# A change to a kernel

A Trainium2 kernel in raw Bass. Each change is traced through the code before it is run; then its result is given, and at the end why.

## The inputs

From the reference program:

~~~python
D_MODEL = 1024
BATCH = 1
SEQ = 512
DEPTH = 1
GRID_W = 64
CTX_LEN = 256
GLA_HEADS = 4
GLA_DK = 64
GLA_DV = 128
GLA_KEY = GLA_HEADS * GLA_DK
GLA_VAL = GLA_HEADS * GLA_DV
GLA_RANK = 16
GLA_CHUNK = 64
GATE_NORMALIZER = 16.0
POOL_WINDOWS = (2, 4, 8, 16)
POOL_GROUPS = 4
POOL_CH = 128
POOL_WIDTH = POOL_GROUPS * POOL_CH
N_BRANCHES = 2
N_EXPERTS = 16
D_EXPERT = 1024
EC_CAPACITY = 2
EPS = 1e-6
CTX_COLS = (GLA_KEY, GLA_VAL, GLA_RANK, GLA_RANK)
N_CTX_COLS = GLA_KEY + GLA_VAL + 2 * GLA_RANK
ALL_COLS = (N_CTX_COLS, GLA_KEY, GLA_VAL, POOL_WIDTH, N_BRANCHES * D_MODEL)
D_IN = N_CTX_COLS + GLA_KEY + GLA_VAL + POOL_WIDTH + N_BRANCHES * D_MODEL
DEPTH_2 = 2
HEAD_DIM = 64
ROPE_THETA = 10000.0
NORM_EPS = 1e-6
QUERY_BLOCK = 128
N_MEM = 256
SWA_HEADS = 8
SWA_KV_HEADS = 2
SWA_WINDOW = 128
NSA_HEADS = 8
NSA_KV_GROUPS = 2
NSA_CMP_BLOCK = 32
NSA_CMP_STRIDE = 16
NSA_SEL_BLOCK = 64
NSA_N_SEL = 16
NSA_WINDOW = 512
NSA_FORCE_BONUS = 1e4
MLA_HEADS = 8
N_BRANCH = 3
def setup_inputs(seed=0):
    out = dict(first_inputs(seed))
    for name, value in second_inputs(seed + 1).items():
        if name != "x":
            out[name + "_2"] = value
    return out
def setup_inputs(seed=0):
    import zlib
    import numpy as np
    out = dict(_drawn_inputs(seed))
    spreads = {}
    factors = {'ctx': 2.72,
     'c_ctx': 3.761,
     'norm1_g': 6.382,
     'norm2_g': 7.023,
     'b_decay': 6.935,
     'gla_norm_g': 8.0,
     'swa_sinks_2': 5.187,
     'nsa_pe_k_2': 8.0,
     'nsa_pe_v_2': 2.712,
     'mla_q_norm_2': 4.65,
     'mla_kv_norm_2': 2.802,
     'norm_xattn_2': 3.425}
    for name, (base, spread) in spreads.items():
        noise = np.random.default_rng([zlib.crc32(name.encode()), seed]).standard_normal(out[name].shape)
        drawn = base * np.exp(spread * noise) if base else spread * noise
        out[name] = jnp.asarray(drawn.astype(out[name].dtype))
    for name, factor in factors.items():
        out[name] = (out[name] * factor).astype(out[name].dtype)
    return out
~~~

## The kernel

This version passes the check below. Parts that the changes do not touch are left out, as marked.

~~~python
from collections import namedtuple
from contextlib import ExitStack
import concourse.bass as bass
from concourse import mybir
import numpy as np
F32 = mybir.dt.float32
I32 = mybir.dt.int32
U32 = mybir.dt.uint32
ALU = mybir.AluOpType
ACT = mybir.ActivationFunctionType
AX = mybir.AxisListType
P = 128
T, D, CTX, MEM = 512, 1024, 256, 256
# ... lines 14 to 19 left out
HEADS, HD = 8, 64
NCMP = (T - 32) // 16 + 1
CB = 32
# ... lines 23 to 28 left out
RING = 8
# ... lines 30 to 39 left out
SLOTS_ONE, SLOTS_EXPERT, SLOTS_LAYER = slots_of(TILES_ONE), TILES_EXPERT // SLOT, slots_of(TILES_LAYER)
SLOTS_MEM = TILES_MEM // SLOT
MEM_PAIRS = (1, 2, 3, 4)
EXPERT = [entry for pair in range(E // 2) for step in range(6)
# ... lines 44 to 49 left out
def ring_places():
    first = [(SLOTS_ONE + i) % RING for i in range(RING)]
# ... lines 52 to 55 left out
    last, before, count, used = {}, [], [], {}
    for s, p in enumerate(place):
        before.append(last.get(p))
        last[p] = s
# ... lines 60 to 63 left out
def numbered(stages):
    first, n = {}, 0
    for name, count in stages:
        first[name] = n
# ... lines 68 to 104 left out
    for key, nk in ([(("m", 0), KD), ("rms_2", KD), ("rms_f1", KD)]
                    + [((name, l), nk) for l in range(LAYERS)
                       for name, nk in (("mix", KD), ("q", 3), ("kv", 2), ("x", KD), ("f", KD))
                       if l or name != "mix"]
                    + [("final", KD)]):
# ... lines 110 to 114 left out
    at, n = {}, 0
    for name, width in parts:
        at[name] = (n, width)
# ... lines 118 to 141 left out
    add = np.full((TT, P, CB), MASKED / 10, np.float32)
# ... lines 143 to 153 left out
    same = (r[:, None] // CHUNK) == (r[None, :] // CHUNK)
# ... lines 155 to 170 left out
def two_blocks(nc, stream, xT_d, ctxT_d, memT_d, pos_d, cst_d, cs1_d, cse_d, inv_d, pr1_d, pr2_d, out_d):
    ctx = ExitStack()
    with ctx:
# ... lines 174 to 188 left out
        bank = ctx.enter_context(nc.psum_tensor("bank", [P, 8, 512], F32))
# ... lines 190 to 237 left out
        first_parts = Parts(
            xfold=[four(a) for a in (sq[:, :, :].rearrange("p b t -> p (b t)"), oT_tail,
# ... lines 240 to 270 left out
        more = arena[:, ARENA - MORE * SLOT * P:ARENA].rearrange("p (s c) -> p s c", s=MORE)
# ... lines 272 to 277 left out
        Q = carve(4096, "p (m t) -> p m t", m=8)
# ... lines 279 to 285 left out
        probs = carve(3 * 2 * T, "p (b g n) -> p b g n", b=3, g=2)
# ... lines 287 to 292 left out
        cmpb = [carve(32 * NCMP, "p (m g c) -> p m g c", m=16, g=2),
                probs.rearrange("p b g n -> p (b g n)")[:, 0:32 * NCMP].rearrange("p (m g c) -> p m g c", m=16, g=2)]
        cmp_hid = carve(2 * CB, "p (g c) -> p g c", g=2)
        cmp_hid4 = carve(8 * CB, "p (g t c) -> p g t c", g=2, t=4)
        shifted = [K[:, 2:4, :], K[:, 4:6, :]]
        kcmp = carve(CB)
        vcmp = carve(4 * P, "p (t d) -> p t d", t=4)
        nbias = carve(4 * 8, "p (b n) -> p b n", b=4)
        den = carve(4 * 8, "p (b n) -> p b n", b=4)
        rden = carve(4 * 8, "p (b n) -> p b n", b=4)
        xfold = [lat[:, 2 * i:2 * i + 2, :].rearrange("p m t -> p (m t)") for i in range(3)] + [carve(4 * H2)]
        xfold = [a.rearrange("p (k t) -> p k t", k=4) for a in xfold]
        pflat = probs.rearrange("p b g n -> p (b g n)")
# ... lines 306 to 312 left out
        yfold = [a.rearrange("p m t -> p (m t)").rearrange("p (k t) -> p k t", k=4)
                 for a in (K[:, 0:2, :], K[:, 2:4, :], Q[:, 0:2, :], Q[:, 2:4, :])]
        out_sums = [a.rearrange("p (g n) -> p g n", g=2) for a in (V[:, 0:1024], V[:, 1024:2048])]
        out_sums += [rot, pflat[:, 0:1024].rearrange("p (g n) -> p g n", g=2)]
        parts = [first_parts, Parts(xfold, gate_sums, branch_sums, branch4, ofold, oq, yfold, out_sums)]
# ... lines 318 to 320 left out
        cosR, sinR = probs[:, 0, 0, :], probs[:, 0, 1, :]
# ... lines 322 to 336 left out
        def c_(name):
            o, w = CST[name]
            return cst[:, o:o + w]
        def p1(name, i=None):
            o, w = PR1[name]
            return pr1[:, o:o + w] if i is None else pr1[:, o + i:o + i + 1]
        def p2(name, i=None):
            o, w = PR2[name]
            return pr2[:, o:o + w] if i is None else pr2[:, o + i:o + i + 1]
# ... lines 346 to 397 left out
        scored, biased, exped, scaled = sem("scored"), sem("biased"), sem("exped"), sem("scaled")
# ... lines 399 to 424 left out
        out_ready = sem("out_ready")
        class Numbers:
            def __init__(self, first, made_sem, taken_sem, base, shift=0, fixed=None):
                self.first, self.made_sem, self.taken_sem = first, made_sem, taken_sem
                self.base, self.shift, self.fixed = base, shift, fixed or {}
            def no(self, name, t=0):
                return self.first[name] + t
            def bank(self, n):
                return bank[:, self.fixed.get(n, BANK0 + (self.base + n + self.shift) % BANKS), :]
            def wait_made(self, eng, n):
                eng.wait_ge(self.made_sem, self.base + n + 1)
            def wait_taken(self, eng, n):
# ... lines 437 to 451 stand in the diff
                k0 = max(0, qt - 1)
                for t in range(4):
                    pair(0, qt, P * (qt + 1 - k0), "window",
                         [[(Q[r, t, now], K[r, 0, P * k0:P * (qt + 1)]) for r in half]],
                         [[vtok[:, j, r] for j in range(k0, qt + 1)] for r in half],
                         [(r, slice(P * t, P * t + P)) for r in half], sink=t, end=t == 3)
            for qt in reversed(range(TT)):
# ... lines 459 to 467 stand in the diff
                    compressed()
                for t in range(4):
                    for branch in (1, 2):
                        pair(1, qt, P * (qt + 1), "causal",
                             [[(Q[r, 4 + t, now], K[r, branch - 1, 0:P * (qt + 1)]) for r in half]],
# ... lines 473 to 479 stand in the diff
                now = slice(P * qt, P * qt + P)
                for t in range(4):
                    pair(2, qt, P * (qt + 1), "causal",
                         [[(Q[r, t, now], K[r, t, 0:P * (qt + 1)]) for r in half],
# ... lines 484 to 497 stand in the diff
        UNITS = units()
        N_UNITS = len(UNITS)
        SECTION = [[u for u in UNITS if u["sec"] == s] for s in range(4)]
        kv_d = [nc.dram_tensor(f"memory_kv{l}", (P, 2048), F32, kind="Internal").ap() for l in range(LAYERS)]
        block = ctx.enter_context(nc.Block())
        @block.sync
        def _(sp):
            def wait_free(s):
                if s < SLOTS_ONE:
                    sp.wait_ge(slot_read, s + 1)
                    return
                if s >= LAYER_AT[0]:
                    sp.wait_ge(slot_read, s + 1 - 6 * (E // 2) - SLOTS_MEM)
                    return
                kind, q, k = EXPERT[s - SLOTS_ONE]
                if kind == "memory":
# ... lines 514 to 516 left out
                else:
                    pair, step = divmod(q, 6)
                    sp.wait_ge((gate_made, up_made, gate_made, up_made, y_made, y_made)[step],
                               2 * pair + (0, 0, 1, 1, 0, 1)[step] + 1)
            for s in range(SLOTS):
                if BEFORE[s] is not None:
# ... lines 523 to 527 left out
        def _(pe):
# ... lines 529 to 567 left out
            def gemm(n, rhs, nk, width=T, m=P, normed=None):
                b = begin(n)
                for k in range(nk):
                    if normed is not None:
# ... lines 572 to 588 left out
            def ms_sum(key, width=T):
# ... lines 590 to 594 left out
                mm(bank[:, MS_BANK, 0:width], c_("ones"), sq[:, 0, 0:width], True, False, free=False)
                pe.wait_ge(squared, sq0 + nk)
                mm(bank[:, MS_BANK, 0:width], c_("ones"), sq[:, 1, 0:width], False, True).then_inc(ms_made, 1)
            def product(b, lhs, rhs, count, first, told, after=None):
                for k in range(count):
                    ins = mm(b[:, 0:H2], lhs(k), rhs(k), first and k == 0, k == count - 1, loose=True)
                    if after is not None:
                        after(k)
                ins.then_inc(told, 1)
# ... lines 604 to 613 left out
            def merge(e):
                xfold, gate_sums, branch_sums, _, ofold, oq, _, _ = parts[min(e, 1)]
                for i in range(4):
# ... lines 617 to 638 left out
                    product(bank[:, 1, :], sums(1), lambda k: xfold[1][:, k, :], 4, True, mprod_made)
                    if e == 0 and i == 0:
                        pe.wait_ge(o_made, 3)
                    product(bank[:, 2, :], sums(0), lambda k: xfold[0][:, k, :], 4, True, mprod_made)
# ... lines 643 to 660 left out
                    product(bank[:, 1, :], sums(2), lambda k: xfold[2][:, k, :], 4, False, mprod_made)
# ... lines 662 to 673 left out
                    product(bank[:, 1, :], tiles(1, 1), lambda k: xfold[3][:, k, :], 4, False, mprod_made)
# ... lines 675 to 901 left out
            def part(n, ks):
# ... lines 903 to 932 left out
            def intra(s):
                pr, m = s // 4, s % 4
                pe.wait_ge(masked, s + 1)
                for dr in range(2):
                    for i in range(2):
                        hh = 2 * pr + i
# ... lines 939 to 951 left out
            def head_sum(hh):
                if hh:
                    pe.wait_ge(rstd_o, hh)
                pe.wait_ge(o_squared, hh + 1)
                mm(bank[:, MS_BANK, :], c_("ones"), osq[:, hh, :], True, True).then_inc(o_summed, 1)
# ... lines 957 to 1049 left out
            def square_sum(t):
                pe.wait_ge(both_squared, t + 1)
                mm(bank[:, 0, :], c_("ones"), sq[:, t % 2, :], t == 0, t == KD - 1, free=False).then_inc(both_summed, 1)
            def both(b, lhs, told):
                for k in range(8):
# ... lines 1055 to 1057 left out
                    ins.then_inc(slot_read if k < 7 else told, 1)
# ... lines 1059 to 1116 left out
            for l in range(LAYERS):
# ... lines 1118 to 1256 left out
                def mla_taken(kind, i):
                    N[0].wait_taken(pe, no("mla", MLA[kind, i]))
# ... lines 1259 to 1302 left out
            ms_sum("final")
        @block.scalar
        def _(act):
# ... lines 1306 to 1308 left out
            def norm_squares(key, src, width=T, ready=None, tiles=None):
                i, sq0, add0, nk = NORMS[key]
                for k in range(nk) if tiles is None else tiles:
                    if ready is not None:
# ... lines 1313 to 1316 left out
            def norm_root(key, slot_, features, width=T):
                i = NORMS[key][0]
                act.wait_ge(ms_made, i + 1)
                act.activation(rstd[:, slot_, 0:width], bank[:, MS_BANK, 0:width], ACT.Ln, bias=c_("eps"),
                               scale=1.0 / features)
                act.drain()
                act.activation(rstd[:, slot_, 0:width], rstd[:, slot_, 0:width], ACT.Exp, scale=-0.5
# ... lines 1324 to 1330 left out
            act.activation(gboth, gboth, ACT.Exp, scale=0.5).then_inc(gain_made, 1)
# ... lines 1332 to 1335 left out
            for i, (src, width) in enumerate(((x, T), (hc, CTX))):
# ... lines 1337 to 1345 left out
                act.activation(rstd[:, i, 0:width], bank[:, 3 + i, 0:width], ACT.Ln, bias=c_("eps"), scale=1.0 / D)
                act.drain()
                act.activation(rstd[:, i, 0:width], rstd[:, i, 0:width], ACT.Exp, scale=-0.5).then_inc(rstd_made, 1)
# ... lines 1349 to 1356 left out
            for d in range(4):
# ... lines 1358 to 1360 left out
                act.activation(las[:, 1, :], las[:, 1, :], ACT.Exp, scale=-1.0)
                act.drain()
                act.activation(las[:, 1, :], las[:, 1, :], ACT.Ln, bias=1.0).then_inc(la_log, 1)
# ... lines 1364 to 1367 left out
                act.activation(kd, las[:, 2, :], ACT.Exp, scale=-s).then_inc(expo_kd, 1)
                act.activation(decay[:, d, :], las[:, 0, :].rearrange("p (c t) -> p c t", c=12)[:, :, 63 if d < 2 else 0],
                               ACT.Exp, scale=s)
                if d == 0:
                    N.wait_made(act, n1("v", 1))
                act.activation(qe[:, d, :], las[:, 0, CTX:], ACT.Exp, scale=s)
                act.activation(qm[:, d, :], las[:, 1, CTX:], ACT.Exp, scale=s)
                act.activation(km[:, d, :], las[:, 1, CTX:], ACT.Exp, scale=-s).then_inc(expo_out, 1)
# ... lines 1376 to 1380 left out
            for hh in range(4):
                N.wait_taken(act, n1(f"g{hh}"))
                act.activation(gT[:, hh, :], gT[:, hh, :], ACT.Silu).then_inc(g_silu, 1)
                act.wait_ge(heads_done, hh + 1)
                act.activation(osq[:, hh, :], bank[:, hh, :], ACT.Square).then_inc(o_squared, 1)
                act.wait_ge(o_summed, hh + 1)
                if hh >= 2:
                    act.wait_ge(o_made, hh - 1)
                act.activation(rstd[:, hh % 2, :], bank[:, MS_BANK, :], ACT.Ln, bias=c_("eps"), scale=1.0 / DV)
                act.drain()
                act.activation(rstd[:, hh % 2, :], rstd[:, hh % 2, :], ACT.Exp, scale=-0.5).then_inc(rstd_o, 1)
            pool_gate(7, sig[:, 1, :])
            def gates(N, name, count, func, first, between=None):
                for t in range(first, count):
                    if t == 2 and between is not None:
# ... lines 1396 to 1400 left out
            def merge_gates(e, between=None):
                for i in range(4):
# ... lines 1403 to 1414 left out
                    if between is not None:
# ... lines 1416 to 1433 left out
            act.activation(aff[:, 1, :, :], aff[:, 0, :, :], ACT.Exp).then_inc(affe, 1)
# ... lines 1435 to 1493 left out
            act.activation(rstd[:, 0, :], bank[:, 0, :], ACT.Ln, bias=c_("eps2"), scale=1.0 / D)
            act.drain()
            act.activation(rstd[:, 0, :], rstd[:, 0, :], ACT.Exp, scale=-0.5).then_inc(both_root, 1)
            for l in range(LAYERS):
                N = Numbers(LAYS[l][0], made2, taken2, LAY_BASE[l], LAY_SHIFT[l], LAY_FIXED)
                no = N.no
                ub = l * N_UNITS
                def attend(sec, between=None):
                    us = SECTION[sec]
                    for s in range(len(us) + 3):
                        if s < len(us):
                            u = us[s]
                            n = ub + u["n"]
                            act.wait_ge(biased, n + 1)
                            if u["kind"] == "cmp":
                                p = probs[:, n % 3, :, 0:4 * CB]
                                act.activation(p, p, ACT.Exp).then_inc(exped, 1)
                            else:
# ... lines 1512 to 1521 stand in the diff
                            n = ub + u["n"]
                            act.wait_ge(turned, n + 1)
                            if n >= 2:
                                act.wait_ge(pv_made, n - 1)
                            act.activation(probsT[:, n % 2, :, 0:P * u["nb"]], bank[:, 4:6, 0:P * u["nb"]], ACT.Copy
                                           ).then_inc(turned_out, 1)
                        if s >= 3 and us[s - 3]["end"]:
                            u = us[s - 3]
                            qt = u["qt"]
                            act.wait_ge(pv_made, ub + u["n"] + 1)
                            act.activation(OT[:, :, P * qt:P * qt + P],
                                           bank[:, 6 + u["og"] % 2, :].rearrange("p (k t) -> p k t", k=4), ACT.Copy
                                           ).then_inc(o_out, 1)
                        if between is not None:
# ... lines 1536 to 1541 left out
                def rotated(name, j, quarters, told=True):
# ... lines 1543 to 1549 left out
                    if told:
# ... lines 1551 to 1570 left out
                act.activation(cmp_hid4[64:P, :, :, 0:NCMP], bank[:, 0, :][64:P, 0:2 * NCMP]
                               .rearrange("p (g t c) -> p g t c", g=2, t=1).to_broadcast([64, 2, 4, NCMP]), ACT.Silu)
# ... lines 1573 to 1612 left out
            norm_squares("final", lambda k: x[:, k, :], ready=lambda k: act.wait_ge(x_made, LAYERS * KD + k + 1))
            norm_root("final", 0, D)
# ... lines 1615 to 1619 left out
        def _(pool):
# ... lines 1621 to 1624 left out
            for g, w in enumerate(WINDOWS):
# ... lines 1626 to 1668 left out
        def _(dve):
# ... lines 1670 to 1672 left out
            def take(N, n, out, src=None, m=P, width=512):
                N.wait_made(dve, n)
                dve.tensor_copy(out, N.bank(n)[0:m, 0:width] if src is None else src).then_inc(N.taken_sem, 1)
            def norm(src, dst, gain, slot_, nk, width=T, shift=None, inc=None):
                for k in range(nk):
                    ins = dve.scalar_tensor_tensor(out=dst(k), in0=src(k), scalar=gain(k), in1=rstd[:, slot_, 0:width],
                                                   op0=ALU.mult, op1=ALU.mult)
                    if shift is None and inc is not None:
                        ins.then_inc(inc, 1)
                if shift is not None:
                    dr()
                    for k in range(nk):
                        ins = dve.tensor_scalar(dst(k), dst(k), shift(k), None, ALU.add)
                        if inc is not None:
# ... lines 1687 to 1698 left out
            def modulations(i, turned_):
                return dve.tensor_tensor(mods[:, 16 * i:16 * i + 16, :].rearrange("p (j q) c -> p j q c", j=4),
                                         turned_.rearrange("p (q j r) -> p j q r", q=4, j=4)[:, :, :, 0:2],
                                         p1("ada_b")[:, 16 * i:16 * i + 16].rearrange("p (j q c) -> p j q c", j=4, c=1)
                                         .to_broadcast([P, 4, 4, 2]), ALU.add)
# ... lines 1704 to 1736 left out
            def chain_a(d):
                if d >= 1:
                    dve.wait_ge(expo_out, d)
                for i, (o, w) in enumerate(((CTX, T), (0, CTX))):
# ... lines 1741 to 1745 left out
            def chain_b(d):
# ... lines 1747 to 1754 left out
                if d >= 2:
                    dve.tensor_tensor(las[:, 1, :], las[:, 2, :], las[:, 0, :], ALU.subtract)
                    dr()
                    dve.tensor_tensor(ch(las[:, 1, :]), ch(las[:, 1, :]),
                                      ch(las[:, 0, :])[:, :, 63:64].to_broadcast([P, 12, CHUNK]), ALU.add)
# ... lines 1760 to 1762 left out
                mid, last = (31, 63) if d < 2 else (32, 0)
# ... lines 1764 to 1782 left out
            def pool_merge(t, gate):
# ... lines 1784 to 1786 left out
                dve.tensor_tensor(y[:, t, :], gate, N.bank(n), ALU.mult).then_inc(taken1, 2)
# ... lines 1788 to 1837 left out
            def head_out(hh):
                dve.wait_ge(rstd_o, hh + 1)
# ... lines 1840 to 1842 left out
                dve.wait_ge(g_silu, hh + 1)
                dve.tensor_tensor(oT[:, hh, :], oT[:, hh, :], gT[:, hh, :], ALU.mult).then_inc(o_made, 1)
# ... lines 1845 to 1847 left out
            def fold(out, b11, b12, b21, b22, told):
# ... lines 1849 to 1853 left out
                dve.tensor_tensor(out(3), b21, out(1), ALU.subtract).then_inc(told, 1)
            def fold_input(step, xfold):
                (b11, b12), (b21, b22) = [[hq[:, u, :, v, :] for v in range(2)] for u in range(2)]
                if step in (2, 3):
                    dr()
                return dve.tensor_tensor(xfold[(0, 2, 1, 3)[step]], (b12, b22, b22, b21)[step],
                                         (b11, b12, xfold[0], xfold[1])[step], ALU.subtract)
# ... lines 1861 to 1914 left out
            def merge_pairs(e):
                first, last, e2 = e in (1, 4), e in (0, 3, 6), e // 3
# ... lines 1917 to 1988 left out
            def out_round(e2, r):
# ... lines 1990 to 2003 left out
                for g in range(2):
                    dve.wait_ge(oprod_made, 14 * q + g + 1)
                    if e2 == 0:
                        for u in range(2):
                            t = 4 * r + 2 * u + g
                            ins = dve.scalar_tensor_tensor(out=xo_[:, r, u, g, :, :],
                                                           in0=bank[:, one[g], 0:H2].rearrange("p (v t) -> p v t", v=1)
                                                           .to_broadcast([P, 2, H2]), scalar=mods[:, 16 + t, 0:1],
                                                           in1=xo_[:, r, u, g, :, :], op0=ALU.mult, op1=ALU.add)
                    else:
                        ins = dve.tensor_tensor(xo_[:, r, :, g, :, :], xo_[:, r, :, g, :, :],
                                                bank[:, one[g], 0:H2].rearrange("p (u v t) -> p u v t", u=1, v=1)
                                                .to_broadcast([P, 2, 2, H2]), ALU.add)
# ... lines 2017 to 2038 left out
            for s in range(8):
# ... lines 2040 to 2052 left out
                if s == 2:
                    fold_input(0, first_parts.xfold)
                if s == 3:
                    fold_input(2, first_parts.xfold).then_inc(xfold_early, 1)
# ... lines 2057 to 2065 left out
            fold_input(1, first_parts.xfold)
            fold_input(3, first_parts.xfold).then_inc(xfold_made, 1)
# ... lines 2068 to 2080 left out
            dve.tensor_reduce(stat[:, 0, :], lg, AX.X, ALU.max)
            dr()
            dve.tensor_tensor(aff[:, 0, :, :], lg, stat[:, 0, :].rearrange("p (m o) -> p m o", o=1)
                              .to_broadcast([P, TT, E]), ALU.subtract).then_inc(taken1, 1)
            dr().then_inc(affx, 1)
            dve.wait_ge(affe, 1)
            dve.tensor_reduce(stat[:, 1, :], aff[:, 1, :, :], AX.X, ALU.add)
            dr()
            dve.reciprocal(stat[:, 1, :], stat[:, 1, :])
            dr()
            dve.tensor_tensor(aff[:, 2, :, :], aff[:, 1, :, :], stat[:, 1, :].rearrange("p (m o) -> p m o", o=1)
                              .to_broadcast([P, TT, E]), ALU.mult).then_inc(aff_made, 1)
# ... lines 2093 to 2114 left out
            for m in range(TT):
                dve.tensor_tensor(selx[:, m, :, :],
                                  slot_tok[:, m, :].rearrange("p (e c) -> p e c", c=1).to_broadcast([P, E, CAP]),
                                  ce_("iota").rearrange("p (e c) -> p e c", e=1).to_broadcast([P, E, CAP]),
# ... lines 2119 to 2128 left out
            def angles(i):
                s_, c_t, f, sg_ = ((h[:, 1, :], h[:, 0, :], "freq", "sign"),
                                   (h[:, 3, :], h[:, 2, :], "freqM", "signM"))[i]
                dve.tensor_scalar(s_, posf, c_(f), None, ALU.mult)
# ... lines 2133 to 2142 left out
                dve.tensor_scalar(s_, s_, c_(sg_), None, ALU.mult)
# ... lines 2144 to 2187 left out
            for l in range(LAYERS):
# ... lines 2189 to 2193 left out
                def turned_tile(name, j, out, cos_, sin_, factor=1.0, low=0, raw=None):
# ... lines 2195 to 2197 left out
                    if raw is not None:
                        dve.tensor_scalar(raw, N.bank(n), factor, None, ALU.mult)
                    first = turn1 if low == 0 else out
                    dve.scalar_tensor_tensor(out=first, in0=N.bank(n), scalar=factor, in1=cos_, op0=ALU.mult, op1=ALU.mult)
# ... lines 2202 to 2204 left out
                    dve.tensor_tensor(out[low:P, :], first[low:P, :], turn2[low:P, :], ALU.add).then_inc(taken2, 1)
                    dr()
                def attend(sec, between=None):
                    us = SECTION[sec]
                    def told(ins):
                        ins.then_inc(stat_made, 1)
                        stats[0] += 1
                        dve.wait_ge(stat_made, stats[0])
                    for s in range(len(us) + 1):
                        if s < len(us):
                            u = us[s]
                            n, nk = ub + u["n"], u["nk"]
                            S = bank[:, 2 * (n % 2):2 * (n % 2) + 2, :]
                            dve.wait_ge(scored, n + 1)
                            if u["kind"] == "cmp":
                                if n >= 3:
                                    dve.wait_ge(turned, n - 2)
                                o = CB * u["qt"]
                                S4 = S[:, :, 0:nk].rearrange("p g (t c) -> p g t c", t=4)
                                dve.tensor_tensor(S4, S4, c_("cmp_add")[:, o:o + CB]
                                                  .rearrange("p (g t c) -> p g t c", g=1, t=1)
                                                  .to_broadcast([P, 2, 4, CB]), ALU.add)
                                dr()
                                nb8 = nbias[:, n % 4, :].rearrange("p (g t) -> p g t", g=2)
                                told(dve.tensor_reduce(nb8, S4, AX.X, ALU.max, negate=True))
                                dve.tensor_tensor(probs[:, n % 3, :, 0:nk].rearrange("p g (t c) -> p g t c", t=4), S4,
                                                  nb8.rearrange("p g (t c) -> p g t c", c=1).to_broadcast([P, 2, 4, CB]),
                                                  ALU.add).then_inc(biased, 1)
                            else:
                                w = nk
                                if u["kind"] == "window":
                                    o = CST["causal"][0] + P - nk
                                    dve.tensor_tensor(S[:, :, 0:nk], S[:, :, 0:nk],
# ... lines 2238 to 2254 stand in the diff
                            dve.wait_ge(exped, n + 1)
                            if u["kind"] == "cmp":
                                p4 = probs[:, n % 3, :, 0:4 * CB].rearrange("p g (t c) -> p g t c", t=4)
                                r8 = rden[:, n % 4, :].rearrange("p (g t) -> p g t", g=2)
                                told(dve.tensor_reduce(den[:, n % 4, :].rearrange("p (g t) -> p g t", g=2), p4, AX.X, ALU.add))
                                told(dve.reciprocal(rden[:, n % 4, :], den[:, n % 4, :]))
                                told(dve.tensor_tensor(rden[:, n % 4, :], rden[:, n % 4, :],
                                                       sgate[:, u["qt"], :].rearrange("p (h b) -> p h b", b=3)[:, :, 0],
                                                       ALU.mult))
# ... lines 2264 to 2277 stand in the diff
                            between(s)
                dve.wait_ge(loaded_pr2, l * 16 + 16)
                dve.memset(cmp_hid, 0.0)
                dve.memset(cmp_hid4, 0.0)
                dve.memset(vcmp, 0.0)
                if l:
                    wait_root("mix")
                else:
                    dve.wait_ge(both_root, 1)
                root = rstd[:, 0, :]
                mix_gain = gmix0 if l == 0 else p2("norm_mix")
                dve.tensor_tensor(cosR, cosT, root, ALU.mult)
                dve.tensor_tensor(sinR, sinT, root, ALU.mult)
                dr()
                for j in range(5):
                    if j == 1:
                        norm(lambda k: x[:, k, :], lambda k: h[:, k, :], lambda k: mix_gain[:, k:k + 1], 0, KD, inc=h_made)
                    turned_tile("a_fm", j, Q[:, j, :] if j < 4 else K[:, 0, :], cosR, sinR, HD ** -0.5 if j < 4 else 1.0)
                    if j >= 3:
                        for step in (2 * j - 6, 2 * j - 5):
                            ins = fold_input(step, xfold)
# ... lines 2299 to 2314 left out
                def blocks(i, name):
                    for g in range(2):
                        src = shifted[i][:, g, :]
                        win = bass.AP(tensor=src.tensor, offset=src.offset, ap=[list(src.ap[0]), [2, 16], [16, NCMP]])
                        ins = dve.tensor_tensor(cmpb[i][:, :, g, :], win, p2(name).rearrange("p (m o) -> p m o", o=1)
                                                .to_broadcast([P, 16, NCMP]), ALU.add)
# ... lines 2321 to 2323 left out
                def b_tile(name, j):
                    i = (2 * int(name[-1]) + j + 4) % 6
                    turned_tile(name, j, Q[:, 4 + i, :] if i < 4 else K[:, i - 4, :], cosT, sinT,
                                HD ** -0.5 if i < 4 else 1.0, raw=Q[:, i, :] if i < 4 else None)
# ... lines 2328 to 2332 left out
                dve.tensor_copy(kcmp, bank[:, 1, 0:CB])
                dve.wait_ge(cmp_made, 2 * l + 2)
                for t in range(4):
                    r = slice(CB * t, CB * t + CB)
# ... lines 2337 to 2339 left out
                def b_between(s):
# ... lines 2341 to 2343 left out
                    if s == 4:
                        dve.wait_ge(rot_made, l * N_ROT + at + 1)
                        dve.tensor_scalar(Q[:, i, :], N.bank(n), HD ** -0.5, None, ALU.mult)
                        dve.scalar_tensor_tensor(out=turn1, in0=N.bank(n), scalar=HD ** -0.5, in1=cosT,
                                                 op0=ALU.mult, op1=ALU.mult)
                    if s == 5:
# ... lines 2350 to 2352 left out
                        dve.tensor_tensor(Q[:, 4 + i, :], turn1, turn2, ALU.add).then_inc(taken2, 1)
# ... lines 2354 to 2372 left out
                def mla_take(kind, i):
                    n = no("mla", MLA[kind, i])
                    if kind == "key":
                        take(N, n, K[:, i, :])
                        return
                    if kind == "value":
# ... lines 2379 to 2381 left out
                    if kind == "nope":
                        dve.tensor_scalar(Q[:, i, :], N.bank(n), MLA_D ** -0.5, None, ALU.mult).then_inc(taken2, 1)
                    elif kind == "rope":
                        dve.scalar_tensor_tensor(out=Q[:, 4 + i, :], in0=N.bank(n), scalar=MLA_D ** -0.5, in1=cosM,
                                                 op0=ALU.mult, op1=ALU.mult).then_inc(taken2, 1)
                    else:
                        dve.scalar_tensor_tensor(out=turn2, in0=N.bank(n), scalar=MLA_D ** -0.5, in1=sinM,
                                                 op0=ALU.mult, op1=ALU.mult)
                        dr()
                        dve.tensor_tensor(Q[:, 4 + i, :], Q[:, 4 + i, :], turn2, ALU.add).then_inc(taken2, 1)
                        dr()
                for tile in MLA_TILES[0:10]:
                    mla_take(*tile)
                def mla_between(s):
# ... lines 2396 to 2404 stand in the diff
                merge_pairs(3 + 3 * l)
                out_round(1 + l, 0)
                out_round(1 + l, 1)
                def residual(name, tell=False, gain_=None):
                    for t in range(8):
                        n = no(name, t)
                        N.wait_made(dve, n)
                        dve.tensor_tensor(x[:, t, :], N.bank(n), x[:, t, :], ALU.add).then_inc(taken2, 1)
                        if tell:
                            dr().then_inc(x_made, 1)
                        if gain_ is not None:
                            scaled_input(t, gain_)
                wait_root("x")
                for j in range(4):
                    N.wait_made(dve, no("xq", j))
                    dve.scalar_tensor_tensor(out=Q[:, j, :], in0=N.bank(no("xq", j)), scalar=P ** -0.5, in1=rstd[:, 0, :],
# ... lines 2421 to 2451 left out
                def down_sum(p, chunks):
                    s0 = FF_AT[l] + 2 * NFF + 6 * p
                    parts = []
                    for c in chunks:
# ... lines 2456 to 2460 left out
                        parts.append(([a[:, 4 * c:4 * c + n, :] for a in down_sums],
# ... lines 2462 to 2523 left out
                def finished(t):
                    dr().then_inc(x_made, 1)
                    if gain_ is not None:
                        scaled_input(t, gain_)
                for p in range(4):
                    q = 4 * l + p
                    xq = xflat[:, 2 * T * p:2 * T * p + 2 * T].rearrange("p (i t) -> p i t", i=4)
                    def add_product(i, b, part):
                        dr()
                        dve.wait_ge(down_made, 7 * q + i + 1)
                        dve.tensor_tensor(xq[:, part, :], xq[:, part, :], bank[:, b, 0:H2], ALU.add).then_inc(down_taken, 1)
                    dve.wait_ge(down_made, 7 * q + 1)
                    dve.tensor_tensor(xq, xq, bank[:, 0, 0:H2].rearrange("p (i t) -> p i t", i=1)
                                      .to_broadcast([P, 4, H2]), ALU.add).then_inc(down_taken, 1)
# ... lines 2538 to 2549 left out
            dve.wait_ge(rstd_made, NORMS["final"][0] + 3)
# ... lines 2551 to 2560 left out
def weight_stream(w):
    stream = np.zeros((SLOTS, P, SLOT * P), np.float32)
    at = [0]
    def put(block, tiles=1):
        s, c = divmod(at[0], SLOT)
# ... lines 2566 to 2576 left out
        at[0] = slots * SLOT
# ... lines 2578 to 2631 left out
    for e in range(0, E, 2):
        for step, (half, name) in enumerate(((0, "w_gate_e"), (0, "w_up_e"), (1, "w_gate_e"), (1, "w_up_e"),
# ... lines 2634 to 2640 left out
    for l in range(LAYERS):
# ... lines 2642 to 2647 left out
        def merge(b, name):
            branch = w[name][l]
            if b < 2:
                branch = branch.reshape(2, 4, HD, D).transpose(1, 0, 2, 3).reshape(4 * P, D)
# ... lines 2652 to 2676 left out
        for kind, i in MLA_TILES:
# ... lines 2678 to 2742 left out
def kernel(**inputs):
# ... lines 2744 to 2756 left out
    args = [nc.dram_tensor(name, a.shape, mybir.dt.from_np(a.dtype), kind="ExternalInput").ap()
            for name, a in arrays.items()]
    args.append(nc.dram_tensor("outT", (P, KD, T), F32, kind="ExternalOutput").ap())
# ... lines 2760 to 2762 left out
~~~

## The check

Each version is built for the chip and then run in the instruction-level simulator with its race detector on. The run must end, and the outputs must be finite and agree with the reference within bounds. A version can fail by a data race, a semaphore race, a deadlock, NaN or inf, wrong values, a read of memory that it has not written, or a refusal by the build. The simulator fills memory that was never written with NaN and refuses most reads of bytes that still belong to an earlier tile.

## Change 1, to the kernel above

~~~diff
--- before.py
+++ after.py
@@ -437,15 +437,23 @@
                 eng.wait_ge(self.taken_sem, self.base + n + 1)
         def units():
             out = []
-            def pair(sec, qt, nk, kind, qk, values, outs, first=True, final=True, sink=None, gate=None, end=False):
+            def pair(sec, qt, nk, kind, qk, values, outs, first=True, final=True, sink=None, gate=None, end=False, joins=False):
                 nb = nk // P
-                pv = [(outs[i][0], outs[i][1], values[i][b], i, slice(P * b, P * b + P),
+                u, j = (out[-1], 1) if joins else (None, 0)
+                pv = [(outs[i][0], outs[i][1], values[i][b], i, slice(nk * j + P * b, nk * j + P * b + P),
                        first and b == 0, final and b == nb - 1)
                       for b, i in ([(b, i) for b in range(nb) for i in range(2)] if sec < 3 else
                                    [(b, i) for i in range(2) for b in range(nb)])]
-                out.append(dict(sec=sec, qt=qt, nk=nk, nb=nb, kind=kind, sink=sink, gate=gate, end=end,
-                                s=[(i, slice(0, nk), q, k, part is qk[0], part is qk[-1])
-                                   for part in qk for i, (q, k) in enumerate(part)], pv=pv))
+                s = [[(i, slice(nk * j, nk * j + nk), q, k, part is qk[0] and j == 0, part is qk[-1]) for i, (q, k) in enumerate(part)]
+                     for part in qk]
+                if joins:
+                    u["subs"], u["nb"], u["end"] = 2, 2 * nb, end
+                    u["s"] = [a + b for a, b in zip(u["s"], s)]
+                    u["gate"] = u["gate"] and u["gate"] + [gate]
+                    u["pv"] += pv
+                    return
+                out.append(dict(sec=sec, qt=qt, nk=nk, nb=nb, subs=1, kind=kind, sink=sink, gate=gate and [gate], end=end,
+                                s=s, pv=pv))
             half = [slice(64 * g, 64 * g + 64) for g in range(2)]
             for qt in reversed(range(TT)):
                 now = slice(P * qt, P * qt + P)
@@ -459,9 +467,9 @@
                 now = slice(P * qt, P * qt + P)
                 last = qt == TT - 1
                 def compressed():
-                    out.append(dict(sec=1, qt=qt, nk=4 * CB, nb=1, kind="cmp", sink=None, gate=0, end=last,
-                                    s=[(g, slice(CB * t, CB * t + CB), Q[half[g], t, now], kcmp[half[g], :], True, True)
-                                       for t in range(4) for g in range(2)],
+                    out.append(dict(sec=1, qt=qt, nk=4 * CB, nb=1, subs=1, kind="cmp", sink=None, gate=None, end=last,
+                                    s=[[(g, slice(CB * t, CB * t + CB), Q[half[g], t, now], kcmp[half[g], :], True, True)
+                                        for t in range(4) for g in range(2)]],
                                     pv=[(half[g], slice(P * t, P * t + P), vcmp[:, t, half[g]], g, slice(0, P),
                                          t == 0 and not last, last) for t in range(4) for g in range(2)]))
                 if not last:
@@ -473,7 +481,8 @@
                              [[vtok[:, j, P * branch + r.start:P * branch + r.stop] for j in range(qt + 1)] for r in half],
                              [(r, slice(P * t, P * t + P)) for r in half],
                              first=last and t == 0 and branch == 1, final=branch == 2 and not last,
-                             gate=(3 * t + branch, 3 * (t + 4) + branch), end=t == 3 and branch == 2 and not last)
+                             gate=(3 * t + branch, 3 * (t + 4) + branch), end=t == 3 and branch == 2 and not last,
+                             joins=branch == 2 and qt < 2)
                 if last:
                     compressed()
             for qt in reversed(range(TT)):
@@ -484,14 +493,15 @@
                           [(Q[r, 4 + t // 2, now], K[r, 4, 0:P * (qt + 1)])
                            for r in (slice(32 * (t % 2), 32 * (t % 2) + 32), slice(64 + 32 * (t % 2), 96 + 32 * (t % 2)))]],
                          [[vmla[:, j, 64 * hh:64 * hh + 64] for j in range(qt + 1)] for hh in (2 * t, 2 * t + 1)],
-                         [(r, slice(P * t, P * t + P)) for r in half], end=t == 3)
+                         [(r, slice(P * t, P * t + P)) for r in half], end=t == 3, joins=t % 2 and qt < 2)
             for qt in range(TT):
                 now = slice(P * qt, P * qt + P)
                 for t in range(2):
                     pair(3, qt, MEM, "full", [[(Q[:, hh, now], K[:, hh, 0:MEM]) for hh in (2 * t, 2 * t + 1)]],
                          [[vmla[:, j, P * hh:P * hh + P] for j in range(2)] for hh in (2 * t, 2 * t + 1)],
-                         [(slice(0, P), slice(P * hh, P * hh + P)) for hh in (2 * t, 2 * t + 1)], end=t == 1)
+                         [(slice(0, P), slice(P * hh, P * hh + P)) for hh in (2 * t, 2 * t + 1)], end=t == 1, joins=t == 1)
             for i, u in enumerate(out):
+                u["s"] = [entry for part in u["s"] for entry in part]
                 u["n"] = i
                 u["og"] = 4 * u["sec"] + (TT - 1 - u["qt"] if u["sec"] < 3 else u["qt"])
             return out
@@ -1512,10 +1522,12 @@
                                 if n >= 3:
                                     act.wait_ge(turned, n - 2)
                                 w = u["nk"] + (u["sink"] is not None)
-                                for side in range(2):
-                                    ins = act.activation(probs[:, n % 3, side, 0:w], bank[:, 2 * (n % 2) + side, 0:w],
-                                                         ACT.Exp, bias=nbias[:, n % 4, side:side + 1],
-                                                         accum_out=den[:, n % 4, side:side + 1])
+                                for i in range(2 * u["subs"]):
+                                    side, j = divmod(i, u["subs"])
+                                    c = slice(u["nk"] * j, u["nk"] * j + w)
+                                    ins = act.activation(probs[:, n % 3, side, c], bank[:, 2 * (n % 2) + side, c],
+                                                         ACT.Exp, bias=nbias[:, n % 4, i:i + 1],
+                                                         accum_out=den[:, n % 4, i:i + 1])
                                 ins.then_inc(exped, 1)
                         if 1 <= s <= len(us):
                             u = us[s - 1]
@@ -2238,17 +2250,27 @@
                                                       cst[:, o:o + nk].rearrange("p (g c) -> p g c", g=1)
                                                       .to_broadcast([P, 2, nk]), ALU.add)
                                 elif u["kind"] == "causal":
-                                    dve.tensor_tensor(S[:, :, nk - P:nk], S[:, :, nk - P:nk],
-                                                      c_("causal").rearrange("p (g c) -> p g c", g=1)
-                                                      .to_broadcast([P, 2, P]), ALU.add)
+                                    if u["subs"] == 1:
+                                        dve.tensor_tensor(S[:, :, nk - P:nk], S[:, :, nk - P:nk],
+                                                          c_("causal").rearrange("p (g c) -> p g c", g=1)
+                                                          .to_broadcast([P, 2, P]), ALU.add)
+                                    else:
+                                        Sj = S[:, :, 0:2 * nk].rearrange("p g (j c) -> p g j c", j=2)[:, :, :, nk - P:nk]
+                                        dve.tensor_tensor(Sj, Sj, c_("causal").rearrange("p (g j c) -> p g j c", g=1, j=1)
+                                                          .to_broadcast([P, 2, 2, P]), ALU.add)
                                 if u["sink"] is not None:
                                     w = nk + 1
                                     dve.tensor_copy(S[:, :, nk:w], p2("sinks").rearrange("p (g t) -> p g t", g=2)
                                                     [:, :, u["sink"]:u["sink"] + 1])
                                 if u["kind"] != "full":
                                     dr()
-                                dve.tensor_reduce(nbias[:, n % 4, 0:2], S[:, :, 0:w], AX.X, ALU.max, negate=True
-                                                  ).then_inc(biased, 1)
+                                if u["subs"] == 1:
+                                    ins = dve.tensor_reduce(nbias[:, n % 4, 0:2], S[:, :, 0:w], AX.X, ALU.max, negate=True)
+                                else:
+                                    ins = dve.tensor_reduce(nbias[:, n % 4, 0:4].rearrange("p (g j) -> p g j", g=2),
+                                                            S[:, :, 0:2 * nk].rearrange("p g (j c) -> p g j c", j=2),
+                                                            AX.X, ALU.max, negate=True)
+                                ins.then_inc(biased, 1)
                         if s >= 1:
                             u = us[s - 1]
                             n = ub + u["n"]
@@ -2264,14 +2286,15 @@
                                 dve.tensor_tensor(p4, p4, r8.rearrange("p g (t c) -> p g t c", c=1)
                                                   .to_broadcast([P, 2, 4, CB]), ALU.mult).then_inc(scaled, 1)
                             else:
-                                told(dve.reciprocal(rden[:, n % 4, 0:2], den[:, n % 4, 0:2]))
-                                for side in range(2):
-                                    p = probs[:, n % 3, side, 0:u["nk"]]
-                                    r = rden[:, n % 4, side:side + 1]
+                                told(dve.reciprocal(rden[:, n % 4, 0:2 * u["subs"]], den[:, n % 4, 0:2 * u["subs"]]))
+                                for i in range(2 * u["subs"]):
+                                    side, j = divmod(i, u["subs"])
+                                    p = probs[:, n % 3, side, u["nk"] * j:u["nk"] * (j + 1)]
+                                    r = rden[:, n % 4, i:i + 1]
                                     if u["gate"] is None:
                                         ins = dve.tensor_scalar(p, p, r, None, ALU.mult)
                                     else:
-                                        g = u["gate"][side]
+                                        g = u["gate"][j][side]
                                         ins = dve.tensor_scalar(p, p, r, sgate[:, u["qt"], g:g + 1], ALU.mult, ALU.mult)
                                 ins.then_inc(scaled, 1)
                         if between is not None:
@@ -2396,9 +2419,9 @@
                     if s < 3:
                         for tile in MLA_TILES[10 + 2 * s:12 + 2 * s]:
                             mla_take(*tile)
-                    if s in (8, 10, 12, 14):
-                        ins = fold_input(s // 2 - 4, xfold)
-                        if s == 14:
+                    if s in (4, 5, 6, 7):
+                        ins = fold_input(s - 4, xfold)
+                        if s == 7:
                             ins.then_inc(xfold_made, 1)
                 attend(2, mla_between)
                 merge_start(l, 2)
~~~

### Trace

1. The hunks, in order.
- H1, `pair`: adds `joins`; a joined call extends `out[-1]` (`subs`, `nb`, `end`, `s`, `gate`, `pv`) at columns `nk*j`; `start` for j=1 is False. Touches score banks 0-3, `probsT`, banks 4-5, PV banks 6-7.
- H2, `compressed`: adds `subs=1`, `gate=None`, nested `s`.
- H3, section 1: `joins=branch == 2 and qt < 2`.
- H4, section 2: `joins=t % 2 and qt < 2`; section 3: `joins=t == 1`; `s` flattened. N_UNITS shrinks.
- H5, ScalarE exp: `2*subs` activations, `nbias`/`den` column i.
- H6, VectorE mask and max over a 4-D view of S.
- H7, VectorE reciprocal and scaling, `gate[j][side]`.
- H8, `mla_between`: folds move from s = 8, 10, 12, 14 to s = 4..7; `xfold`, `xfold_made`.

2. Sizes. Section 1, qt=1: nk=256, joined width 512, nb=4; qt=0: nk=128, width 256, nb=2. Section 2 the same. Section 3: nk=MEM=256, width 512, nb=4. A bank holds 512 fp32 and `probs` is `b=3, g=2` with n=512; `bank[:, 4:6, 0:P * u["nb"]]` reaches 512, as unjoined qt=3 does. `nbias`, `den`, `rden` have 8 columns a slot, 4 are used. Joined units have `sink=None`, so w=nk. No bound is crossed.

3. Which unit is `out[-1]`? Section 1, qt=1: cmp, (t0,b1), join b2, (t1,b1), join, and so on; always the branch-1 pair of the same t and nk. Section 2: t=1 joins t=0, t=3 joins t=2 with `end=True`. Section 3: t=1 joins t=0, `end=True`. Section 1 `end` is set at t=3, branch 2, copied by `u["end"]`. Counts per section: 16; 9+9+5+5=28 (was 36); 4+4+2+2=12 (was 16); 4 (was 8).

4. Score accumulation, section 2, qt=1. `zip` and flattening give: nope j0 side 0, side 1 (start True), nope j1 side 0, side 1 (start False), then rope j0, rope j1 (start False). Each side has its own bank. Does nope j1 add to stale scores? The Trainium skill, "PSUM — Partial Sum Buffer", states that a first matmul clears the written-bits of the whole bank on the quadrants it writes, and that a later matmul without the flag overwrites where bits are clear, provided the columns are disjoint. Q has 128 columns, so all four quadrants are cleared. Columns 256:512 are overwritten by nope j1, then rope j0 adds on 0:256 and rope j1 on 256:512. No second start clears j0's bits. Sections 1 and 3 have one part: j0 starts, j1 overwrites its own columns.

5. Row tiles. The same page warns that writes from different row tiles into one bank collide. Section 2, side 0: nope uses rows 0:64; rope j0 (t even) rows 0:32; rope j1 (t odd) rows 32:64, both into the side-0 bank. Side 1: rows 64:96, then 96:128. Sequence of the rope part: bank A rows 0:32, bank B rows 64:96, bank A rows 32:64, bank B rows 96:128. Before, one unit held only a nope tile and a rope tile inside its rows; two disjoint row tiles into one bank, one matmul apart, are new. The tensor-side loop that consumes `u["s"]` is left out, so whether a wait separates them is not visible. In sections 1 and 3 both j use identical rows per side, so nothing new arises there.

6. PV entries. `probsT` side i at `nk*j + P*b` matches transposes of `probs` blocks 0..nb-1, whose columns H7 scales at `nk*j`. Flags are unchanged per entry. Section 1, qt=1, t0: branch 1 blocks 0,1 then branch 2 blocks 0,1 into columns 0:128 of the PV bank, the old order. Section 2: t0 entries then t1 entries, start at b=0 each, the old order. Section 3 runs side by side: hh0 b0,b1, hh1, hh2, hh3; each group ends before the next start.

7. Statistics. VectorE writes `nbias[.., 0:4]` as `(g j)`, column 2g+j. ScalarE: `divmod(i, 2)` gives side=i//2, j=i%2, column i=2·side+j. Same map in H7 for `rden` and `gate[j][side]`; `gate` becomes `[gate_b1, gate_b2]`, and stays None in sections 2 and 3 through `u["gate"] and`. The cmp branches never read `gate` in the printed lines. `den` columns 0:4 are written by `accum_out` before `exped`; `dve.wait_ge(exped, n + 1)` precedes the reciprocal, and `told` orders it before the scaling.

8. H6 operands. `Sj` has partition plus three free dims, like the cmp `S4`; one PSUM tensor input, the mask from SBUF. For nk=128 `nk - P:nk` is 0:128 of each j; for 256 it is columns 128:256 and 384:512. `dr()` follows for causal units. The reduce reads 0:2nk, all written in step 4 and guarded by `dve.wait_ge(scored, n + 1)`. Semaphores still rise once per unit on `biased`, `exped`, `scaled`, on the last instruction, and n is renumbered densely, so n%2, n%3, n%4 rotate as before.

9. Steps of `between`. VectorE runs s in `range(len(us) + 1)`: section 2 now ends at s=12, so s=14 would never come; H8 puts the increment at s=7, once, and `xfold_made` keeps its count. Section 1's s==4 and s==5 remain within 0..28. Section 3 has s 0..4; its calls of `attend` and the tensor and scalar hooks are left out.

10. Earlier folds. `xfold[0..2]` alias `lat`. Do the folds overwrite `lat` while projections read it? At s=0,1,2 `mla_take` covers `MLA_TILES[10:16]`; each take begins on the product having been made (`N.wait_made` in `take`; the nope and rope wait is left out). s=4 still follows those takes in VectorE order, and units 0..7 are unjoined qt=3,2, so the only loss is the margin of four units. Whether `MLA_TILES` ends at 16 is left out. Fold order stays 0,1,2,3; steps 2 and 3 read `xfold[0]`, `xfold[1]` behind `dr()`.

11. PV bank reuse. `6 + og % 2` alternates per qt; section 3 now has one unit per qt, so bank 6 returns two units later while ScalarE copies it at s+3. The tensor-side wait on `o_out` is left out; ScalarE's copy of unit n needs only `pv_made` n+1 and comes one iteration after the `probsT` copy of n+1 and in the same iteration as that of n+2, so a wait keyed on `og` forms no cycle.

12. Weighing. Indices, flags, counts and bounds agree on every printed line. No fault is certain. The riskiest new access is the start-less j=1 score matmul, closed by `part is qk[0] and j == 0` with disjoint slices `nk * j`. The open risks are the two rope row tiles sharing a bank (step 5) and the earlier folds over `lat` (step 10), both decided by unprinted lines. The forecast is a pass.

Verdict before the run: it passes the check (chance of passing: 66 in 100).

### Result

The version failed with a data race.

~~~text
PsumBankConflict: PSUM bank conflict (core 0): PE WRITE(bank) and the earlier PE WRITE(bank) both use PSUM bank 0, partitions 0-31, and nothing orders them: the earlier instruction is PE instruction #3617 and engine PE is only synchronized with PE instructions through #3588. PSUM collision: two Tensor Engine matmuls from different row tiles (stationary operands at SBUF partitions 0 and 32, tiling mode 32x128) write the same PSUM bank quadrant (partitions 0-127 and 0-127) without ordering. The PE array runs different row tiles of one tiling mode concurrently; on trn2 this is NRT error 1004 (PSUM_COLLISION) at 4 or more fp32 columns per matmul and silently wrong sums at 1-2 columns.
Prior Instruction I-6652 :  PE Matmult out=[dt.float32@bank_set:[[4096, 128], [1, 256]]] in=[dt.float32@arena_set+8525:[[28112, 32], [1, 256]], dt.float32@arena_set+4557:[[28112, 32], [1, 128]]] start_tensor_calc=False stop_tensor_calc=True tile_size=(32, 128) tile_position=(0, 0) 
Current Instruction I-6654 :  PE Matmult out=[dt.float32@bank_set+256:[[4096, 128], [1, 256]]] in=[dt.float32@arena_set+908109:[[28112, 32], [1, 256]], dt.float32@arena_set+904141:[[28112, 32], [1, 128]]] start_tensor_calc=False stop_tensor_calc=True tile_size=(32, 128) tile_position=(32, 0) 
~~~

## Trying a fix

Step 5 found this fault: in section 2, rope j0 (I-6652, SBUF partition 0) and rope j1 (I-6654, partition 32) write bank 0 unordered. `joins=t % 2 and qt < 2` pairs unlike `t % 2`. A repair can pair equal row tiles; joining t=2 to 0 and 3 to 1 keeps the join.

~~~diff
--- before.py
+++ after.py
@@ -488,5 +488,5 @@
             for qt in reversed(range(TT)):
                 now = slice(P * qt, P * qt + P)
-                for t in range(4):
+                for t in (range(4) if qt >= 2 else (0, 2, 1, 3)):
                     pair(2, qt, P * (qt + 1), "causal",
                          [[(Q[r, t, now], K[r, t, 0:P * (qt + 1)]) for r in half],
@@ -494,5 +494,5 @@
                            for r in (slice(32 * (t % 2), 32 * (t % 2) + 32), slice(64 + 32 * (t % 2), 96 + 32 * (t % 2)))]],
                          [[vmla[:, j, 64 * hh:64 * hh + 64] for j in range(qt + 1)] for hh in (2 * t, 2 * t + 1)],
-                         [(r, slice(P * t, P * t + P)) for r in half], end=t == 3, joins=t % 2 and qt < 2)
+                         [(r, slice(P * t, P * t + P)) for r in half], end=t == 3, joins=t >= 2 and qt < 2)
             for qt in range(TT):
                 now = slice(P * qt, P * qt + P)
~~~

Within each joined unit both rope parts now use the same rows per side. Section 2 still has 12 units and starts at even unit 44, so even t stays on banks 0 and 1. The pair (1, 3) still ends the group, and each query, value and output slice follows its own t. The remaining risk lies in unprinted hooks, the earlier folds over `lat`, or section 3, none of which the first run proved. Chance of passing: 84 in 100.

The patched version passed the check.

The run confirms that the patch cures the fault: each joined unit of section 2 now has one 32-row rope tile per score bank. It adds no wait and keeps the number of joins, both layers' unit counts and the earlier folds; only the order of t and the pairs that are joined in section 2 at qt 1 and 0 change. The patched version was not run on a chip. The joins of sections 1 and 3 and the moved folds passed along with it, though no run tested them alone.

## Why change 1 failed

The deciding rule is in the message and in the Trainium skill, "PSUM — Partial Sum Buffer": different row tiles of one tiling mode must not write one bank and quadrant unsynchronised, and disjoint columns do not help. At 256 columns a chip would raise error 1004 (not run).

The starting kernel was protected because a unit held one 32-row tile per bank and consecutive units alternate banks by `n % 2`; the wait at bank reuse is left out.

The trace in hindsight. Step 5 found the pair, "two disjoint row tiles into one bank, one matmul apart, are new", then left it open: "whether a wait separates them is not visible". It allowed for a wait in the tensor loop without checking where one could come from. The diff touches no tensor-engine line, adds no wait or drain, and flattens `u["s"]` into tuples of the old form, so nothing in the change orders the two matmuls, and no earlier unit needed such ordering.

Step 12 then ranked "the start-less j=1 score matmul" as riskiest and forecast a pass, although step 5 held a cited rule with no closing line. It listed the two rope row tiles only as an open risk.

Step 10's "margin of four units" holds only for the first fold; the last moves from s=14 to s=7. The patched version keeps the folds at s=4..7, and the simulator accepted them. The counts 16, 28, 12, 4 are right.

To carry over. When a change packs two matmul groups into one PSUM bank, list the start partition and row count of each stationary operand per bank and quadrant. Two different row tiles of one tiling mode that write the same bank and quadrant, with no wait or explicit drain that orders them, are a collision even on disjoint columns.
